# A change to a kernel

A Trainium2 kernel in raw Bass. Each change is traced through the code before it is run; then its result is given, and at the end why.

## The inputs

From the reference program:

~~~python
D_MODEL = 1024
BATCH = 1
SEQ = 256
DEPTH = 2
N_MIXERS = 2
ALPHA = (2 * DEPTH) ** 0.25
BETA = (8 * DEPTH) ** -0.25
CHUNK = 64
LN_EPS = 1e-5
NEG_BIG = -1e30
GLA_HEADS = 4
GLA_DK = D_MODEL // 2
GLA_DV = D_MODEL
GLA_RANK = 16
GLA_TEMP = 16.0
GLA_IN = 2 * GLA_DK + 2 * GLA_DV + GLA_RANK
MLSTM_HEADS = 4
MLSTM_DH = D_MODEL // MLSTM_HEADS
CONV_W = 4
MLSTM_IN = 4 * D_MODEL + 2 * MLSTM_HEADS
N_EXPERTS = 16
N_GROUPS = 4
TOP_K = 2
D_FF = D_MODEL // 2
N_GLA_LAYERS = (DEPTH + 1) // 2
N_MLSTM_LAYERS = DEPTH // 2
HEAD_DIM = 64
A_Q_HEADS = 8
A_KV_HEADS = 2
B_GROUPS = ((128, 1), (512, 4), (2048, 16))
B_HEADS = 4
N_B = len(B_GROUPS)
D_FF_2 = 4 * D_MODEL
GRID_W = 64
ROPE_THETA = 10000.0
Q_BLOCK = 128
EPS = 1e-6
A_Q_W = A_Q_HEADS * HEAD_DIM
A_KV_W = A_KV_HEADS * HEAD_DIM
B_W = B_HEADS * HEAD_DIM
IN_SIZES = [A_Q_W, A_KV_W, A_KV_W] + [B_W] * (3 * N_B) + [D_MODEL, D_MODEL]
IN_W = sum(IN_SIZES)
IN_SPLITS = [int(v) for v in np.cumsum(IN_SIZES)[:-1]]
def setup_inputs(seed=0):
    out = dict(first_inputs(seed))
    for name, value in second_inputs(seed + 1).items():
        if name != "x":
            out[name + "_2"] = value
    return out
def setup_inputs(seed=0):
    import zlib
    import numpy as np
    out = dict(_drawn_inputs(seed))
    spreads = {}
    factors = {'gla_b_gate': 2.864,
     'gla_norm_g': 4.01,
     'mlstm_conv_b': 8.0,
     'mlstm_norm_g': 5.806,
     'g_mix_2': 4.83,
     'q_norm_a_2': 8.0,
     'k_norm_a_2': 8.0,
     'q_norm_b_2': 8.0,
     'k_norm_b_2': 8.0}
    for name, (base, spread) in spreads.items():
        noise = np.random.default_rng([zlib.crc32(name.encode()), seed]).standard_normal(out[name].shape)
        drawn = base * np.exp(spread * noise) if base else spread * noise
        out[name] = __import__('jax').numpy.asarray(drawn.astype(out[name].dtype))
    for name, factor in factors.items():
        out[name] = (out[name] * factor).astype(out[name].dtype)
    return out
~~~

## The kernel

This version passes the check below. Parts that the changes do not touch are left out, as marked.

~~~python
import concourse.bass as bass
from concourse import mybir
from contextlib import ExitStack
import numpy as np
F32 = mybir.dt.float32
F32R = mybir.dt.float32r
I32 = mybir.dt.int32
ALU = mybir.AluOpType
ACT = mybir.ActivationFunctionType
AX = mybir.AxisListType
MUL, ADD, SUB, MAX, MIN, NOP = ALU.mult, ALU.add, ALU.subtract, ALU.max, ALU.min, ALU.bypass
ALPHA = float(4 ** 0.25)
# ... lines 13 to 41 left out
        kind, c, half = self.events[self.at]
# ... lines 43 to 113 left out
    place, before, turn, uses = [], [], [], {}
# ... lines 115 to 378 left out
SEGS = [([(0, 8, 0)], []), ([(0, 2, 1), (128, 4, 2)], [(384, 2, 0)]), ([(0, 4, 3)], [(256, 4, 128)]),
# ... lines 380 to 497 left out
def two_block_kernel(nc, D, out, small):
    ctx = ExitStack()
    with ctx:
        def sb(name, shape, dt=F32):
            return ctx.enter_context(nc.sbuf_tensor(name, shape, dt))
        count, at, S = {}, {}, {}
        def signal(kind):
            if kind not in S:
                S[kind] = ctx.enter_context(nc.semaphore(f"s_{kind}"))
            return S[kind]
        def to(kind, *name):
            count[kind] = count.get(kind, 0) + 1
            if name:
                at[name] = (signal(kind), count[kind])
            return signal(kind), 1
# ... lines 513 to 541 left out
        X = sb("X", [128, 2, 1024])
        XLO = sb("XLO", [128, 2, 1024], F32R)
        ACC = sb("ACC", [128, 2048])
        AR = sb("AR", [128, NA])
        AF = nc.alloc_sbuf_tensor_at("AF", [128, NA], F32R, offset=nc.sbuf_base - 4 * NA)
        T2 = sb("T2", [128, 4104], F32R)
        TF = nc.alloc_sbuf_tensor_at("TF", [128, 4096], F32, offset=nc.sbuf_base - 4 * 4104)
        TH = T2[:, 0:2048].rearrange("p (k i) -> p k i", k=8)
        TL = T2[:, 2048:4096].rearrange("p (k i) -> p k i", k=8)
        TMH = T2[:, 8:2056].rearrange("p (k i) -> p k i", k=8)
        TML = T2[:, 2056:4104].rearrange("p (k i) -> p k i", k=8)
# ... lines 553 to 559 stand in the diff
            ap = (AR if dt is None else AF)[:, o:o + n]
            if len(shape) == 1:
                return ap
            names = "abcdef"[:len(shape)]
# ... lines 564 to 577 left out
        place, before, turn, uses = places(chunks, [s for i in range(2) for s in small["spare"][i]])
# ... lines 579 to 589 left out
        def emptied(c):
            if chunks[c][0] == "ada":
                return [("ada", c)]
            two = [unit_of[c, half] for half in range(2)]
            kept = [("used", u) for u, n in two if n is None]
            split = [("lo", n) for u, n in two if n is not None]
# ... lines 596 to 627 left out
        class moe_mem:
# ... lines 629 to 640 left out
            aff, gate = tiny("m_aff", 32), tiny("m_gate", 32)
# ... lines 642 to 645 left out
            og = tiny("m_og", 32)
            fg, fh, fy = ar(4096, 4, 256), ar(5120, 1024), ar(6144, 2, 1024)
        class mlstm_mem:
# ... lines 649 to 653 left out
            fg, it, th, z, q, lf = (tiny(f"l_{n}", 8, 2) for n in ("fg", "it", "th", "z", "q", "lf"))
# ... lines 655 to 697 left out
        def tensor_program(e):
# ... lines 699 to 701 left out
            def mm(o, l, r, a, z):
                return e.matmul(o, l, r, start=a, stop=z, skip_group_check=True)
# ... lines 704 to 719 left out
            def block_a(name, job, kt, xs, th, tl, freed_by, x=None):
                n, i, u = job
                per = 8 // kt
                m = 2 * n + i
                if i == 0:
                    take(name, n)
                p = PS[bank[name, n]]
                o = p[:, 256 * i:256 * i + 256]
                if u == 0:
                    n0 = plan.units[u][2]
                    w.wait_ge(*after("hi", n0))
                    for k in range(kt):
                        if k % 2 == 0:
                            w.wait_ge(*after(*xs[k // 2]))
                        mm(o, hi[n0][:, 128 * k:128 * k + 128], th[:, k, :], k == 0, False)
                        mm(o, hi[n0][:, 128 * k:128 * k + 128], tl[:, k, :], False, False)
                    w.wait_ge(*after("lo", n0))
                    for k in range(kt):
                        ins = mm(o, lo[n0][:, 128 * k:128 * k + 128], th[:, k, :], False, k == kt - 1)
                else:
                    h, l = unit(u)
                for k in range(kt if u else 0):
                    if k % 2 == 0:
                        w.wait_ge(*after(*xs[k // 2]))
                    c = 128 * (kt * (m % per) + k)
                    if l is None:
                        ins = mm(o, h[:, c:c + 128], x[:, k, :], k == 0, k == kt - 1)
                        continue
                    mm(o, h[:, c:c + 128], th[:, k, :], k == 0, False)
                    mm(o, h[:, c:c + 128], tl[:, k, :], False, False)
                    ins = mm(o, l[:, c:c + 128], th[:, k, :], False, k == kt - 1)
                if m % per == per - 1:
                    ins.then_inc(*to("unit", "used", u))
                    if i:
                        also((name, n), ("used", u))
                elif i:
                    ins.then_inc(*to("tile", name, n))
                if i:
                    give((name, n), *freed_by)
            def block_b(name, job, kt, xs, th, tl, freed_by):
                n, gs, us = job
                if gs[0] == 0:
                    take(name, n, 0)
                    take(name, n, 1)
                ends = gs[-1] == kt // 2 - 1
                got = []
                for u in us:
                    got.append(unit(u))
                if n == 0 and gs[0] == 0 and xs[0][0] in ("ln_split", "rms_split"):
                    (h, l), = got
                    w.wait_ge(*after(xs[0][0].replace("split", "hi"), *xs[0][1:]))
                    for t in range(2):
                        for k in range(2):
                            mm(PS[bank[name, 0, t]][:, :], th[:, k, 128 * t:128 * t + 128], h[:, HALF[k]], k == 0, False)
                            mm(PS[bank[name, 0, t]][:, :], th[:, k, 128 * t:128 * t + 128], l[:, HALF[k]], False, False)
                    w.wait_ge(*after(*xs[0]))
                    for t in range(2):
                        for k in range(2):
                            ins = mm(PS[bank[name, 0, t]][:, :], tl[:, k, 128 * t:128 * t + 128], h[:, HALF[k]], False, False)
                    ins.then_inc(*to("unit", "used", us[0]))
                    return
                for t in range(2):
                    o = PS[bank[name, n, t]][:, :]
                    def rows(x, k):
                        return x[:, k, 128 * t:128 * t + 128]
                    for g, u, (h, l) in zip(gs, us, got):
                        w.wait_ge(*after(*xs[g]))
                        for j in range(2):
                            k, c = 2 * g + j, slice(512 * j, 512 * j + 512)
                            mm(o, rows(th, k), h[:, c], k == 0, False)
                            mm(o, rows(th, k), l[:, c], False, False)
                            ins = mm(o, rows(tl, k), h[:, c], False, k == kt - 1)
                        if t:
                            ins.then_inc(*to("unit", "used", u))
                    if t == 0 and ends:
                        ins.then_inc(*to("tile", name, n, 0))
                if ends:
                    also((name, n, 1), ("used", us[-1]))
                    for t in range(2):
                        give((name, n, t), *freed_by, n, t)
# ... lines 800 to 853 left out
                give(("heads", i, g), "heads_lo", i, g)
            def gla():
                m = gla_mem
                xs = [("xs", g) for g in range(4)]
# ... lines 858 to 868 stand in the diff
                        route(0, a[0])
                    elif what == "glr":
                        p = take("glr")
                        glr = VE["glr"].rearrange("p (k r) -> p k r", k=8)
# ... lines 873 to 875 left out
                        for k in range(8):
                            ins = mm(p[0:16, 0:256], glr[:, k, :], F[:, k, :], k == 0, k == 7)
# ... lines 878 to 913 left out
                    elif what == "values":
# ... lines 915 to 917 left out
                        for n in range(2):
                            w.wait_ge(*after("v_out", n, 1))
# ... lines 920 to 1089 left out
            def full_tensor(i):
# ... lines 1091 to 1100 left out
                for x in range(16):
# ... lines 1102 to 1105 left out
                    for n in range(2):
                        for f in range(4):
                            for k in range(8):
                                c = 1024 * (k // 2 % 2) + 512 * (k % 2) + 128 * f
                                ins = mm(spare[2 * n + f // 2][:, 256 * (f % 2):256 * (f % 2) + 256],
                                         raw[2 * n + k // 4][:, c:c + 128], F[:, k, :], k == 0, k == 7)
# ... lines 1112 to 1125 left out
            def mlstm():
                m = mlstm_mem
                xs = [("ln_split", 1, g) for g in range(4)]
                heads = [("heads_lo", 1, g) for g in range(4)]
# ... lines 1130 to 1140 stand in the diff
                        route(1, a[0])
                    elif what == "g_rows":
                        p = take("g_rows")
                        mg = VE["mgate"].rearrange("p (k e) -> p k e", k=8)
                        w.wait_ge(*after("ln_split", 1, 3))
                        for k in range(8):
                            ins = mm(p[0:8, 0:256], mg[:, k, :], F[:, k, :], k == 0, k == 7)
# ... lines 1148 to 1197 left out
                    elif what == "values":
# ... lines 1199 to 1204 left out
                        for n in range(2):
                            w.wait_ge(*after("v_out1", n, 1))
# ... lines 1207 to 1229 left out
            def modulate(l, blk, sums, first):
                src = block_mem.XN
                for what, *a in walk_rms(feed, sums, first):
                    if what == "sum_turn":
                        sum_turn(a[0])
                    elif what == "rms_turn":
# ... lines 1236 to 1239 left out
                        turn_columns("rms", src, a[0], l, blk)
# ... lines 1241 to 1247 left out
            def attention(l, sums):
                m = block_mem
                xs = [("rms_split", l, 0, g) for g in range(4)]
                pairs = [first for n in range(6) for first in [sum(h for q in SEGS[:n] for _, h, _ in q[0]) // 2]]
                tile_of = {}
                for n, (qk, _) in enumerate(SEGS):
                    for x in range(sum(h for _, h, _ in qk) // 2):
# ... lines 1255 to 1263 stand in the diff
                    elif what == "ba":
                        block_a(f"ba{l}", a, 4, [("heads_o", l, 1), ("heads_o", l, 3)], m.OH, m.OL, ("a_out", l, a[0]))
                    elif what == "o":
                        block_b(f"o_{l}", a, 8, [("mixed", l, g) for g in range(4)], TH, TL, ("x_mid", l))
# ... lines 1268 to 1280 left out
                    elif what == "score":
                        two = (2 * a[0], 2 * a[0] + 1)
                        _, n, of, qs, ks, _, g = SETS[two[0]]
                        for j in two:
# ... lines 1285 to 1288 left out
                        for q in range(2):
                            keys = slice(128 * q, 128 * q + 128) if len(qs) > 1 else slice(0, 256)
                            for x, (qp, kp) in enumerate(zip(qs, ks)):
                                for s, j in enumerate(two):
# ... lines 1293 to 1297 left out
                        for j in two:
# ... lines 1299 to 1309 left out
                    elif what == "value":
                        two = (2 * a[0], 2 * a[0] + 1)
                        i, n, of, *_ = SETS[two[0]]
# ... lines 1313 to 1316 left out
                        for j in two:
# ... lines 1318 to 1321 left out
                        if n:
                            for k in range(2):
                                for q in range(2):
                                    for s, j in enumerate(two):
# ... lines 1326 to 1328 left out
                        else:
                            for k in range(2):
                                for s, j in enumerate(two):
# ... lines 1332 to 1334 left out
                        ins.then_inc(*to("tile", "value", l, two[1]))
                        also(("value", l, two[0]), ("value", l, two[1]))
# ... lines 1337 to 1342 left out
            def feed_forward(l, sums):
                m = block_mem
                def down(i, x, t, n, h, lw):
# ... lines 1346 to 1348 left out
                    mm(o, rh, lw[:, HALF[n]], False, False)
                    return mm(o, rl, h[:, HALF[n]], False, k == 31)
                for what, *a in walk_ff(feed, sums):
                    if what == "up":
                        i, xs, us = a
                        if xs[0] == 0:
# ... lines 1355 to 1358 left out
                            got.append(unit(u))
                        for g in range(4):
                            w.wait_ge(*after("rms_hi" if i == 0 else "rms_split", l, 2, g))
                            for x, u, (h, lw) in zip(xs, us, got):
                                o = p[:, 256 * x:256 * x + 256]
                                for k in (2 * g, 2 * g + 1):
                                    c = slice(128 * k, 128 * k + 128)
                                    mm(o, h[:, c], TMH[:, k, :], k == 0 and x == xs[0], False)
                                    if i:
                                        mm(o, h[:, c], TML[:, k, :], False, False)
                                    ins = mm(o, lw[:, c], TMH[:, k, :], False, i > 0 and k == 7)
                                if i and g == 3:
                                    ins.then_inc(*to("unit", "used", u))
                            if i == 0:
                                w.wait_ge(*after("rms_split", l, 2, g))
                                for x, u, (h, lw) in zip(xs, us, got):
                                    o = p[:, 256 * x:256 * x + 256]
                                    for k in (2 * g, 2 * g + 1):
                                        ins = mm(o, h[:, 128 * k:128 * k + 128], TML[:, k, :], False, k == 7)
                                    if g == 3:
                                        ins.then_inc(*to("unit", "used", u))
                        also(("ff_up", l, i), ("used", us[-1]))
                        if xs[-1]:
                            give(("ff_up", l, i), "relu", l, i)
                    elif what == "down":
                        i, x, u = a
# ... lines 1385 to 1388 left out
                        h, lw = unit(u)
                        w.wait_ge(*after("square_lo", l, i))
                        for n in range(2):
                            for t in range(2):
                                ins = down(i, x, t, n, h, lw)
# ... lines 1394 to 1424 left out
        def scalar_program(e):
            w = Waits(e)
            feed = Feed(chunks, stops)
            def hi_part(n):
# ... lines 1429 to 1437 left out
                e.activation(hi[n % NC][:, :], raw[place[c]][:, 1024 * half:1024 * half + 1024],
                             ACT.Copy).then_inc(*to("hi", "hi", n))
            def sum_row(key):
                w.wait_ge(*after("sum_up", key))
                e.activation(sum_mem(key), PS[bank["sum_up", key]][:, :], ACT.Copy).then_inc(*to("tile_out", "sum_row", key))
            def column(kind, name, g, scale, bias):
                w.wait_ge(*after(kind + "_turn", *name, 2 * g))
                p, f = turned(PS[bank[(kind + "_turn", *name, 2 * g)]], 2 * g, kind, name)
                e.activation(f, p, ACT.Identity, scale=scale[:, 2 * g:2 * g + 1],
                             bias=bias[:, 2 * g:2 * g + 1]).then_inc(*to("column", kind + "_col", *name, 2 * g))
            def column_hi(kind, name, g):
                two = slice(2 * g, 2 * g + 2)
                w.wait_ge(*after(kind + "_col", *name, 2 * g))
                w.wait_ge(*after(kind + "_col", *name, 2 * g + 1))
                e.activation(parts_of(kind, name)[0][:, two, :], F[:, two, :], ACT.Copy).then_inc(*to("column", kind + "_hi", *name, g))
            rs, nb = tiny("ln_rs", 2), tiny("ln_nb", 2)
            def layer_norm(q, turned):
                gain, shift, _ = norm_mem(q)
                for what, *a in walk_ln(feed, turned):
                    if what == "hi":
                        hi_part(a[0])
                    elif what == "ln_rows":
# ... lines 1460 to 1463 left out
                    elif what == "ln_turn":
                        column("ln", (q,), a[0], gain, shift)
# ... lines 1466 to 1477 left out
            def turn_heads(i, g):
                p = PS[bank["heads", i, g]]
                w.wait_ge(*after("heads", i, g))
                for k in range(2):
                    kt = 2 * g + k
                    ins = e.activation(TH[:, kt, :], p[:, 256 * k:256 * k + 256], ACT.Copy,
                                       scale=halfg[:, 8 * i + kt:8 * i + kt + 1])
                ins.then_inc(*to("column", "heads_hi", i, g))
            def gla():
                m = gla_mem
                for what, *a in walk_gla(feed):
                    if what == "hi":
                        hi_part(a[0])
# ... lines 1491 to 1497 stand in the diff
                        e.activation(m.GL[0:16, :], PS[bank["glr",]][0:16, 0:256], ACT.Copy).then_inc(*to("tile_out", "gl"))
                    elif what == "constants":
                        w.wait_ge(*after("vec"))
                        e.activation(tiny("c_th", 8), VE["c"], ACT.Tanh, scale=0.5).then_inc(*to("func", "c_tanh"))
                        w.wait_ge(*after("cst"))
                        e.activation(IDR[:, :], ident, ACT.Copy).then_inc(*to("func", "ident_r"))
# ... lines 1504 to 1512 left out
                    elif what == "cum":
                        for hp in range(2):
                            w.wait_ge(*after("cum", hp))
                            e.activation(m.BT[:, 2 * hp:2 * hp + 2, :],
                                         PS[bank["cum", hp]][:, :].rearrange("p (h i) -> p h i", h=2),
                                         ACT.Copy).then_inc(*to("tile_out", "b_cum", hp))
# ... lines 1519 to 1527 left out
                    elif what == "qk_out":
                        n = a[0]
                        w.wait_ge(*after("qk", n))
                        dst = (m.QT if n < 2 else m.KT)[:, 2 * (n % 2):2 * (n % 2) + 2, :]
                        e.activation(dst, PS[bank["qk", n]][:, :].rearrange("p (h i) -> p h i", h=2), ACT.Copy,
                                     scale=128 ** -0.5 if n < 2 else 1.0).then_inc(*to("tile_out", "qk_out", n))
                    elif what == "v_out":
# ... lines 1535 to 1537 left out
                        e.activation(m.VV[:, t, HALF[n]], PS[bank["v", n, t]][:, :],
                                     ACT.Copy).then_inc(*to("tile_out", "v_out", n, t))
                    elif what == "r_out":
# ... lines 1541 to 1548 left out
            def moe(i):
                m = moe_mem
                gain, shift, _ = norm_mem(2 * i)
                for what, *a in walk_moe(feed, (0, i)):
                    if what == "hi":
                        hi_part(a[0])
                    elif what == "ln_turn":
                        g = a[0]
                        w.wait_ge(*after("ln_turn", 2 * i, g))
                        e.activation(F[:, 2 * g:2 * g + 2, :], PS[bank["ln_turn", 2 * i, g]][:, :].rearrange("p (k i) -> p k i", k=2),
                                     ACT.Copy).then_inc(*to("column", "ln_col", 2 * i, g))
# ... lines 1560 to 1567 left out
                    elif what == "x_hi":
                        n = a[0]
                        for t in range(2):
                            w.wait_ge(*after("ln_row", 2 * i, t, n))
                            e.activation(m.XH[:, t, HALF[n]], X[:, t, HALF[n]], ACT.Copy).then_inc(*to("func", "x_hi", i, t, n))
                    elif what == "router":
                        w.wait_ge(*after("router", i))
                        e.activation(m.RG, PS[bank["router", i]][:, 0:256], ACT.Copy).then_inc(*to("tile_out", "router_rows", i))
# ... lines 1576 to 1578 left out
                    elif what == "constants":
                        e.activation(m.AI, ident, ACT.Copy, scale=ALPHA).then_inc(*to("func", "alpha", i))
                        b0 = small["cst"][0]["before"][0]
                        e.activation(m.BO, cst[:, b0:b0 + 256], ACT.Copy).then_inc(*to("func", "before", i))
# ... lines 1583 to 1592 left out
                    elif what == "maps":
# ... lines 1594 to 1597 left out
                        e.activation(m.PTR[x % 2], PS[bank["maps", i, x]][:, 0:256], ACT.Copy).then_inc(*to("tile_out", "map", i, x))
# ... lines 1599 to 1604 left out
                    elif what == "turn":
# ... lines 1606 to 1609 left out
                        e.activation(m.G2[x % 2].rearrange("p f e s -> p (f e s)"), PS[bank["turn", i, x]][:, :],
                                     ACT.Copy).then_inc(*to("tile_out", "turned", i, x))
# ... lines 1612 to 1629 left out
            def full_scalar(i):
# ... lines 1631 to 1633 left out
                for k in range(8):
                    v.wait_ge(*after("f_turn", i, k))
                    e.activation(F[:, k, :], PS[spare[k % 4]][:, 0:256], ACT.Copy).then_inc(*to(f"full_func{i}", "f_xt", i, k))
# ... lines 1637 to 1644 left out
            def mlstm():
                m = mlstm_mem
                cw, cb = VE["conv_w"].rearrange("p (j m) -> p j m", j=4), VE["conv_b"]
                for what, *a in walk_mlstm(feed):
# ... lines 1649 to 1654 left out
                    elif what == "log_f" and a[0] == 0:
                        w.wait_ge(*after("f_abs"))
                        e.activation(m.th, m.th, ACT.Tanh, scale=0.5).then_inc(*to("func", "f_tanh"))
# ... lines 1658 to 1663 left out
                    elif what == "v_out":
                        n, t = a
                        w.wait_ge(*after("v1", n, t))
                        e.activation(m.VV[:, t, HALF[n]], PS[bank["v1", n, t]][:, :],
                                     ACT.Copy).then_inc(*to("tile_out", "v_out1", n, t))
                    elif what == "qk_out":
                        n = a[0]
                        w.wait_ge(*after("qk1", n))
# ... lines 1672 to 1676 left out
                        w.wait_ge(*after("conv", n))
# ... lines 1678 to 1681 left out
                    elif what == "og_out":
                        n, t = a
                        w.wait_ge(*after("og", n, t))
                        w.wait_ge(*after("conv_silu", 7))
                        e.activation(m.SO[:, t, HALF[n]], PS[bank["og", n, t]][:, :], ACT.Tanh,
                                     scale=0.5).then_inc(*to("tile_out", "og_out", n, t))
# ... lines 1688 to 1697 left out
            def modulate(l, blk, sums, first):
# ... lines 1699 to 1701 left out
                for what, *a in walk_rms(feed, sums, first):
# ... lines 1703 to 1706 left out
                    elif what == "rms":
                        w.wait_ge(*after("rms", l, blk))
# ... lines 1709 to 1716 left out
            def attention(l, sums):
                m = block_mem
                for what, *a in walk_attention(feed, sums):
                    if what == "hi":
                        hi_part(a[0])
                    elif what == "qkv_out":
                        n, t = a
                        qk, vs = SEGS[n]
                        wide = sum(h for _, h, _ in qk) * 64
                        p = PS[bank[f"qkv{l}", n, t]]
                        w.wait_ge(*after(f"qkv{l}", n, t))
                        for c, h, o in vs:
                            e.activation(m.VB[:, t, o:o + 64 * h], p[:, c:c + 64 * h],
                                         ACT.Copy).then_inc(*to("tile_out", "qkv_v", l, n, t))
# ... lines 1731 to 1733 left out
                        e.activation(m.ST[n % 2][:, t, 0:wide], p[:, 0:wide], ACT.Copy).then_inc(*to("tile_out", "qk_raw", l, n, t))
                        e.activation(m.SQ[n % 2][:, t, 0:wide], p[:, 0:wide],
                                     ACT.Square).then_inc(*to("tile_out", "qkv_out", l, n, t))
                    elif what == "qk_turn":
# ... lines 1738 to 1740 left out
                        for p0 in range(0, np_, 2):
# ... lines 1742 to 1744 left out
                            e.activation(m.QK[:, first + p0:first + p0 + of, :],
                                         p[:, 0:256 * of].rearrange("p (k i) -> p k i", k=of),
                                         ACT.Copy).then_inc(*to("tile_out", "qk_t", l, n, p0 // 2))
                    elif what == "gate_out":
                        n = a[0]
                        w.wait_ge(*after(f"gate{l}", n))
                        w.wait_ge(*after("rope_sum", l, 5))
                        w.wait_ge(*after("tables", l))
                        e.activation(m.GA[:, 2 * n:2 * n + 2, :], PS[bank[f"gate{l}", n]][:, :].rearrange("p (k i) -> p k i", k=2),
                                     ACT.Tanh, scale=0.5).then_inc(*to("tile_out", "gate_out", l, n))
# ... lines 1755 to 1775 left out
                    elif what == "probs":
                        for j in (2 * a[0], 2 * a[0] + 1):
# ... lines 1778 to 1780 left out
                            e.activation(m.PTT[j % 6], PS[bank["probs", l, j]][:, :].rearrange("p (k i) -> p k i", k=2),
                                         ACT.Copy).then_inc(*to("tile_out", "probs_t", l, j))
                    elif what == "value":
# ... lines 1784 to 1786 left out
                        if n == of - 1:
                            tile = x if kind == "a" else 4 + x
                            w.wait_ge(*after("value", l, j))
                            e.activation(m.OH[:, tile, :], PS[bank["value", l, i // 2]][:, 0:256],
                                         ACT.Copy).then_inc(*to("tile_out", "heads_o_hi", l, tile))
                    elif what == "ba_out":
                        n = a[0]
                        w.wait_ge(*after("mix", l, n))
                        e.activation(by_half(TH[:, 2 * n:2 * n + 2, :]), halves(m.GA[:, 8 + 2 * n:10 + 2 * n, :]), ACT.Copy,
                                     scale=0.5).then_inc(*to("column", "mixed_hi", l, n))
# ... lines 1797 to 1805 left out
            def spread_out(l, which, n):
                w.wait_ge(*after("spread", l, which, n))
                e.activation(block_mem.GT[:, which, HALF[n]], PS[bank["spread", l, which, n]][:, :],
                             ACT.Copy).then_inc(*to("tile_out", "spread_out", l, which, n))
            def feed_forward(l, sums):
                m = block_mem
                for what, *a in walk_ff(feed, sums):
                    if what == "hi":
                        hi_part(a[0])
                    elif what == "up_out":
# ... lines 1816 to 1823 left out
                        e.activation(m.RH[i % 2], m.RR[i % 2].rearrange("p (w i) -> p w i", w=2),
                                     ACT.Copy).then_inc(*to("func", "square_hi", l, i))
# ... lines 1826 to 1847 left out
        def vector_program(e):
# ... lines 1849 to 1855 left out
            def lo_part(n):
# ... lines 1857 to 1859 left out
                tt(lo[n % NC][:, :], r, hi[n % NC][:, :], SUB).then_inc(*to("lo", "lo", n))
# ... lines 1861 to 1894 left out
            def rsqrt(o, x, n, two, by=1.0):
                y, p = two[:, 0:n], two[:, n:2 * n]
# ... lines 1897 to 1916 left out
            def column(kind, name, g, scale, shift):
                kt = 2 * g + 1
                w.wait_ge(*after(kind + "_turn", *name, kt))
                p, f = turned(PS[bank[(kind + "_turn", *name, kt)]], kt, kind, name)
                ts(f, p, scale[:, kt:kt + 1], shift[:, kt:kt + 1], MUL,
                   ADD).then_inc(*to("v_column", kind + "_col", *name, kt))
            def column_lo(kind, name, g):
                two = slice(2 * g, 2 * g + 2)
                w.wait_ge(*after(kind + "_hi", *name, g))
                th, tl = parts_of(kind, name)
                tt(tl[:, two, :], F[:, two, :], th[:, two, :], SUB).then_inc(*to("v_split", kind + "_split", *name, g))
            mv, rs, nb = tiny("ln_mv", 4, 2), tiny("ln_rs", 2), tiny("ln_nb", 2)
            def ln_x(q, t, s):
                gb = norm_mem(q)[2]
                if s:
                    w.wait_ge(*last("row_out"))
                else:
# ... lines 1934 to 1942 left out
                else:
                    for n in range(2):
                        if s == 0:
                            stt(X[:, t, HALF[n]], PS[bank["y", 1, t, n]][:, :], mv[:, t, 0:1], gb[:, HALF[n]], SUB,
# ... lines 1947 to 1959 left out
            def layer_norm(q, turned):
                gain, shift, gb = norm_mem(q)
                for what, *a in walk_ln(feed, turned):
# ... lines 1963 to 1967 left out
                    elif what == "ln_rows":
                        for n in range(2):
                            ts(LN_XN[:, 0, HALF[n]], PS[bank["y", 0, 0, n]][:, :], mv[:, 0, 0:1], rs[:, 0:1], SUB,
# ... lines 1971 to 1973 left out
                    elif what == "ln_turn":
                        column("ln", (q,), a[0], gain, shift)
# ... lines 1976 to 2023 left out
            def turn_heads(i, g):
                w.wait_ge(*after("heads_hi", i, g))
                for k in range(2):
                    kt = 2 * g + k
                    ins = stt(TL[:, kt, :], PS[bank["heads", i, g]][:, 256 * k:256 * k + 256],
                              halfg[:, 8 * i + kt:8 * i + kt + 1], TH[:, kt, :], MUL, SUB)
                ins.then_inc(*to("v_split", "heads_lo", i, g))
            def mix_out(i, n, t):
# ... lines 2032 to 2037 left out
                stt(z, z, ALPHA, PS[bank[f"o{i}", n, t]][:, :], MUL, ADD).then_inc(*to("v_out", "o_out", i, n, t))
                w.wait_ge(*last("v_out"))
                stats(t, n, z)
            def gla():
                m = gla_mem
                def gated(n, t):
                    w.wait_ge(*after("normed", 0, n, t))
                    w.wait_ge(*after("r_out", n, t))
                    y = m.YN[:, t, HALF[n]]
                    tt(y, y, m.SR[:, t, HALF[n]], MUL).then_inc(*to("gated", "gated", 0, n, t))
                for what, *a in walk_gla(feed):
                    common(what, a)
# ... lines 2050 to 2056 stand in the diff
                        stt(u, tiny("c_th", 8), 1.0, VE["c"], ADD, MUL).then_inc(*to("step"))
                        w.wait_ge(*last("step"))
                        ts(c_act, u, 0.5, None, MUL, NOP).then_inc(*to("step", "c_act"))
                        ts(halfg, vec[:, g0:g0 + 16], 0.5, None, MUL, NOP).then_inc(*to("step", "halfg"))
                    elif what == "soft":
                        w.wait_ge(*after("log1p"))
                        for q in range(2):
                            stt(m.LB[:, q, :], PS[bank["z", q]][:, :], 0.0, m.LA[:, q, :], MIN,
                                SUB).then_inc(*to("v_out", "log_a", q))
                    elif what == "decay":
                        w.wait_ge(*after("b_cum", 1))
                        tt(m.E3c[:, :, 0:3, :], m.BC[:, :, 0:3, 63:64].broadcast_to([128, 4, 3, 64]), m.BC[:, :, 0:3, :],
                           SUB).then_inc(*to("decay", "b_rest"))
                    elif what == "q_e":
                        w.wait_ge(*after("e_b"))
                        w.wait_ge(*after("qk_out", 3))
# ... lines 2073 to 2087 left out
                    elif what == "scores":
# ... lines 2089 to 2091 left out
                        tt(m.PM[:, h, :], PS[bank["scores0", h]][:, 0:384], C["tri3"], MUL).then_inc(*to("v_out", "masked", h))
                    elif what == "r_out":
# ... lines 2094 to 2096 left out
                        stt(o, o, 1.0, PS[bank["r", n, t]][:, :], ADD, MUL).then_inc(*to("v_out", "r_out", n, t))
# ... lines 2098 to 2112 left out
            def moe(i):
# ... lines 2114 to 2118 left out
                def ranks(x, n, o, more):
                    xs = x.rearrange("p (g e) -> p g e", e=n)
# ... lines 2121 to 2124 left out
                    tt(x4, xs.unsqueeze(2).broadcast_to(shape), xs.unsqueeze(3).broadcast_to(shape),
                       SUB).then_inc(*to("step"))
# ... lines 2127 to 2131 left out
                for what, *a in walk_moe(feed, (0, i)):
# ... lines 2133 to 2146 left out
                    elif what == "ranks":
                        ranks(m.aff, 4, m.rk, 8)
                        stt(m.gate, m.rk, 2.0, m.aff, ALU.is_lt, MUL).then_inc(*to("step"))
                        w.wait_ge(*last("step"))
                        e.tensor_reduce(m.gs, grouped["gate"], AX.X, ADD).then_inc(*to("step"))
# ... lines 2152 to 2156 left out
                    elif what == "x_lo":
                        t, n = a
                        w.wait_ge(*after("x_hi", i, t, n))
                        tt(m.XL[:, t, HALF[n]], X[:, t, HALF[n]], m.XH[:, t, HALF[n]], SUB).then_inc(*to("v_split", "x_lo", i, t, n))
# ... lines 2161 to 2173 left out
                    elif what == "gather" and a[0] == 0 and a[1] % 2:
# ... lines 2175 to 2180 left out
                        ins.then_inc(*to("v_out", "gathered", i, 0, kk))
                    elif what == "gates":
# ... lines 2183 to 2186 left out
                        tt(grouped["gate"], grouped["gate"], own, MUL).then_inc(*to("step"))
# ... lines 2188 to 2194 left out
                        e.tensor_copy(m.ghl[:, :, 0], m.gate).then_inc(*to("step"))
                        w.wait_ge(*last("step"))
                        tt(m.ghl[:, :, 1], m.gate, m.ghl[:, :, 0], SUB).then_inc(*to("step", "gates", i))
# ... lines 2198 to 2215 left out
                    elif what == "y":
# ... lines 2217 to 2219 left out
                        stt(m.YL[:, HALF[n]], PS[bank["down", i, x, n]][:, :], m.GS[:, x:x + 1], m.YH[:, HALF[n]],
                            MUL, SUB).then_inc(*to("v_out", "y_lo", i, x, n))
# ... lines 2222 to 2233 left out
            def full_vector(i):
# ... lines 2235 to 2238 left out
                stt(m.og, m.pm, 64.0, m.gate, ALU.is_gt, MUL).then_inc(*to(f"full_x{i}", "f_x", i))
# ... lines 2240 to 2259 left out
            def mlstm():
# ... lines 2261 to 2263 left out
                def gated(n, t):
                    w.wait_ge(*after("normed", 1, n, t))
                    w.wait_ge(*after("og_out", n, t))
                    y = m.YN[:, t, HALF[n]]
                    stt(y, m.SO[:, t, HALF[n]], 1.0, y, ADD, MUL).then_inc(*to("gated", "gated", 1, n, t))
                for what, *a in walk_mlstm(feed):
# ... lines 2270 to 2275 left out
                    elif what == "log_f" and a[0] == 0:
                        w.wait_ge(*last("step"))
                        stt(m.th, m.fg, -1.0, m.fg, MUL, MAX).then_inc(*to("step", "f_abs"))
                        w.wait_ge(*after("f_tanh"))
                        ts(m.z, m.th, 3.0, None, ADD, NOP).then_inc(*to("step"))
                        w.wait_ge(*last("step"))
                        e.reciprocal(m.z, m.z).then_inc(*to("step"))
                        ts(m.th, m.th, -1.0, 1.0, MUL, ADD).then_inc(*to("step"))
                        w.wait_ge(*last("step"))
                        tt(m.th, m.th, m.z, MUL).then_inc(*to("step"))
                        w.wait_ge(*last("step"))
                        tt(m.z, m.th, m.th, MUL).then_inc(*to("step"))
                    elif what == "log_f":
# ... lines 2289 to 2294 left out
                        stt(m.q, m.q, 1.0, m.th, ADD, MUL).then_inc(*to("step"))
# ... lines 2296 to 2299 left out
                    elif what == "f_cum":
# ... lines 2301 to 2304 left out
                        tt(m.aj, m.it, m.bc, SUB).then_inc(*to("step", "a_j"))
# ... lines 2306 to 2321 left out
                    elif what == "p_logits":
# ... lines 2323 to 2329 left out
                        ins.then_inc(*to("v_out", "p_logit", hp))
                    elif what == "p_mask":
                        w.wait_ge(*after("p_exp"))
                        tt(m.PT, m.PT, C["tri3"].unsqueeze(1).broadcast_to([128, 4, 384]), MUL).then_inc(*to("v_out", "p_masked"))
                    elif what == "qk_out":
                        n = a[0]
                        w.wait_ge(*after("conv0", n))
                        for j in (1, 2, 3):
                            for x in range(2):
                                mt = 2 * n + x
                                o = m.CV[:, mt, j:256]
                                sem, value = last("conv")
                                if j > 1:
                                    w.wait_ge(sem, value - 1)
                                stt(o, PS[bank["qk1", n]][:, 256 * x:256 * x + 256 - j], cw[:, 3 - j, mt:mt + 1], o, MUL,
                                    ADD).then_inc(*to("conv", "conv", n))
# ... lines 2346 to 2383 left out
            def modulate(l, blk, sums, first):
                m = block_mem
                ss, rms, scg = tiny("b_ss", 2), tiny("b_rs", 2), tiny("b_scg", 8)
# ... lines 2387 to 2422 left out
            def attention(l, sums):
# ... lines 2424 to 2469 left out
                for what, *a in walk_attention(feed, sums):
                    common(what, a)
                    if what[0:4] == "rope":
                        n = a[0]
                        par, qk = n % 2, SEGS[n][0]
# ... lines 2475 to 2528 left out
                               m.OH[:, tile, :], SUB).then_inc(*to("v_split", "heads_o", l, tile))
# ... lines 2530 to 2892 left out
    ins = {k: np.asarray(v) for k, v in inputs.items()}
# ... lines 2894 to 2898 left out
~~~

## The check

Each version is built for the chip and then run in the instruction-level simulator with its race detector on. The run must end, and the outputs must be finite and agree with the reference within bounds. A version can fail by a data race, a semaphore race, a deadlock, NaN or inf, wrong values, a read of memory that it has not written, or a refusal by the build. The simulator fills memory that was never written with NaN and refuses most reads of bytes that still belong to an earlier tile. The race detector takes semaphore waits and drains, with what follows from them, as order. Queue order serves between TensorE's matmuls and transposes, except in the row-tile case below; on another engine it does not order a compute instruction's write after an earlier compute instruction's read, whatever the distance. It also counts as data races, when nothing orders them, two engines on one PSUM bank and 32-partition quadrant, reads included; two matmuls from different row tiles of one tiling mode into one bank and quadrant; and two Pool instructions in which different Q7 cores both read or both write the same 16 partitions, the cores being counted from each operand's start partition. A wait on an engine's compute instruction covers its earlier compute instructions. Most reads of SBUF or PSUM bytes last written under another tensor's name are refused, padding included.

## Change 1, to the kernel above

~~~diff
--- before.py
+++ after.py
@@ -553,7 +553,7 @@
         F = sb("F", [128, 8, 256])
         FR = nc.alloc_sbuf_tensor_at("FR", [128, 2048], F32R, offset=nc.sbuf_base - 4 * 2048)
         def parts_of(kind, name):
-            return (TMH, TML) if kind == "rms" and name[1] == 2 else (TH, TL)
+            return TMH, TML
         def ar(o, *shape, dt=None):
             n = int(np.prod(shape))
             assert o + n <= NA
@@ -858,11 +858,11 @@
                 heads = [("heads_lo", 0, g) for g in range(4)]
                 for what, *a in walk_gla(feed):
                     if what == "qk":
-                        block_a("qk", a, 8, xs, TH, TL, ("qk_out", a[0]))
+                        block_a("qk", a, 8, xs, TMH, TML, ("qk_out", a[0]))
                     elif what == "v":
-                        block_b("v", a, 8, xs, TH, TL, ("v_out",))
+                        block_b("v", a, 8, xs, TMH, TML, ("v_out",))
                     elif what == "r":
-                        block_b("r", a, 8, xs, TH, TL, ("r_out",))
+                        block_b("r", a, 8, xs, TMH, TML, ("r_out",))
                     elif what == "o":
                         block_b("o0", a, 8, heads, TH, TL, ("o_out", 0))
                     elif what == "route":
@@ -1130,11 +1130,11 @@
                 causal, one = C["tri3"][:, 0:128], C["ones"][:, 0:1]
                 for what, *a in walk_mlstm(feed):
                     if what == "v":
-                        block_b("v1", a, 8, xs, TH, TL, ("v_out1",))
+                        block_b("v1", a, 8, xs, TMH, TML, ("v_out1",))
                     elif what == "qk":
-                        block_a("qk1", a, 8, xs, TH, TL, ("conv", a[0]), F)
+                        block_a("qk1", a, 8, xs, TMH, TML, ("conv", a[0]), F)
                     elif what == "og":
-                        block_b("og", a, 8, xs, TH, TL, ("og_out",))
+                        block_b("og", a, 8, xs, TMH, TML, ("og_out",))
                     elif what == "o":
                         block_b("o1", a, 8, heads, TH, TL, ("o_out", 1))
                     elif what == "route":
@@ -1255,9 +1255,9 @@
                         tile_of[pairs[n] + x] = (n, x // 2)
                 for what, *a in walk_attention(feed, sums):
                     if what == "qkv":
-                        block_b(f"qkv{l}", a, 8, xs, TH, TL, ("qkv_out", l))
+                        block_b(f"qkv{l}", a, 8, xs, TMH, TML, ("qkv_out", l))
                     elif what == "gate":
-                        block_a(f"gate{l}", a, 8, xs, TH, TL, ("gate_out", l, a[0]))
+                        block_a(f"gate{l}", a, 8, xs, TMH, TML, ("gate_out", l, a[0]))
                     elif what == "bb":
                         block_a(f"bb{l}", a, 2, [("heads_o", l, 5)], m.OH[:, 4:6, :], m.OL[:, 4:6, :],
                                 ("b_out", l, a[0]))
@@ -1491,7 +1491,7 @@
                     elif what == "xs":
                         two = slice(2 * a[0], 2 * a[0] + 2)
                         w.wait_ge(*after("x_t", a[0] // 2))
-                        e.activation(TH[:, two, :], F[:, two, :], ACT.Copy).then_inc(*to("column", "xs_hi", a[0]))
+                        e.activation(TMH[:, two, :], F[:, two, :], ACT.Copy).then_inc(*to("column", "xs_hi", a[0]))
                     elif what == "glr":
                         w.wait_ge(*after("glr"))
                         w.wait_ge(*after("gl_one"))
@@ -2050,7 +2050,7 @@
                     if what == "xs":
                         two = slice(2 * a[0], 2 * a[0] + 2)
                         w.wait_ge(*after("xs_hi", a[0]))
-                        tt(TL[:, two, :], F[:, two, :], TH[:, two, :], SUB).then_inc(*to("v_split", "xs", a[0]))
+                        tt(TML[:, two, :], F[:, two, :], TMH[:, two, :], SUB).then_inc(*to("v_split", "xs", a[0]))
                     elif what == "constants":
                         u, g0 = tiny("c_u", 8), small["vec"][0]["gla_g"][0]
                         w.wait_ge(*after("c_tanh"))
~~~

### Trace

1. The hunks in order.
- `parts_of` now returns `TMH, TML` for every kind and name; before, only kind "rms" with `name[1] == 2` did.
- gla tensor: "qk", "v" and "r" read `TMH, TML`; "o" keeps `TH, TL`.
- mlstm tensor: "v", "qk" and "og" read `TMH, TML`; "o" keeps `TH, TL`. "qk" still passes `F` as `x`.
- attention tensor: "qkv" and "gate" read `TMH, TML`; "ba", "bb" and "o" are unchanged.
- gla scalar "xs" writes `TMH[:, two, :]`.
- gla vector "xs" writes `TML` and reads `TMH`.
No semaphore, PSUM bank, count or shape changes, and no allocation grows.

2. Columns. `T2` is `[128, 4104]`. `TMH = T2[:, 8:2056]` and `TML = T2[:, 2056:4104]` are 2048 columns each, so `(k i)` with k=8 gives i=256. TMH tile 0 is 8:264, tile 3 is 776:1032 and tile 7 is 1800:2056. TML tile 0 is 2056:2312 and tile 7 ends at 4104, exactly the tensor's end. TMH and TML do not meet. TMH tile 7 does share columns 2048:2056 with `TL[:, 0, 0:8]`, and TML tile 0 lies in TL tiles 0 and 1. Mixed use of the two views is therefore the thing to test.

3. Legality. Eight F32R columns are 32 bytes, so the start is element aligned, which is what the Trainium skill's SBUF page demands of an operand. Partitions, engines and dtypes are as before, and the feed-forward already uses these views as matmul operands in `mm(o, h[:, c], TMH[:, k, :], ...)`. The build has nothing new to refuse on these lines.

4. gla xs. ScalarE for a[0]=0 writes TMH 8:520, for 1 writes 520:1032, and for 3 writes 1544:2056, each incrementing "xs_hi". VectorE waits `after("xs_hi", a[0])`, reads the same TMH slice and writes TML 2056:2568 for 0 and 3592:4104 for 3, then increments ("xs", g). PE waits `after(*xs[k // 2])` or `after(*xs[g])` and reads tiles 2g and 2g+1 of both views. Does ScalarE writing group 1 touch what PE reads for group 0? 520:1032 against 8:520 is disjoint. Does the last TMH write reach TML group 0? It stops at 2056, where TML begins. Every byte read in "qk", "v" and "r" has a writer in this phase, columns 4096:4104 included.

5. gla heads. `turn_heads` writes TH after `w.wait_ge(*after("heads", i, g))`, then VectorE writes TL after `after("heads_hi", i, g)`. Suspicion: the first TL write, 2048:2560, lands on TMH tile 7's last 8 columns and on TML tiles 0 and 1. Could a matmul still be reading them? Each complete "qk", "v" or "r" product reads all eight tiles of its stationary or moving view. In the passing version such a product needed every TH and TL tile intact too, so none could follow the first heads write on the PE queue. The walk is unchanged. The wait on the PE's "heads" increment covers its earlier instructions, and VectorE inherits that through "heads_hi". For write after write, ScalarE's older TMH write precedes its own "heads_hi" increment, on which VectorE waits, so columns 2048:2056 are ordered.
The "o" product waits ("heads_lo", 0, g) and reads TH and TL tiles 2g and 2g+1, all in the old view and all freshly written. Writes for g=1, at 512:1024 and 2560:3072, stay clear of the reads for g=0.

6. ln for q=1. `column_hi` waits for both "ln_col" entries of the group. Those come from columns that waited on "ln_turn", a PE instruction following the "o0" products, so old readers of TH and TL are finished before TMH is overwritten. Does the TMH group 3 write touch TL bytes still being read by "o0"? Its ln_turn wait sits behind all of them. `column_lo` takes both views from the same `parts_of` call and waits "ln_hi".
The early path in `block_b` waits "ln_hi" for group 0, reads `th[:, k, ...]` as TMH, then waits ("ln_split", 1, 0) before `tl`. Both now name the shifted views, matching the writer. Middle group g=2: hi 1032:1544, lo 3080:3592, the same columns that PE reads.

7. mlstm "qk". With `l is None` the product takes `x[:, k, :]`, which is F and was not moved; otherwise TMH and TML. For u == 0 the branch reads the passed `th` and `tl`. Both agree with the ln writer. "g_rows" reads F only. The heads phase after it repeats step 5 with i=1.

8. attention, blk 0. The "rms" columns wait on "rms_turn"; hi and lo now go to TMH and TML. "qkv" waits "rms_hi" for the first part and "rms_split" otherwise; it and "gate" read the same views. No printed consumer of blk 0's split still names TH or TL. Blk 2's `parts_of` result is what it was, so "up" is untouched.

9. The mixed result. ScalarE "ba_out" writes `TH[:, 2n:2n+2, :]` after ("mix", l, n), and "o" reads TH and TL through ("mixed", l, g). Question: does a "gate" product still read TMH when n=0 writes 0:512? Each gate product reads all eight tiles, so the passing version had to have every one finished before the very first mixed write, including TH tiles 0 and 1. Shifting the view changes which eight columns are touched, but not the set of instructions that must be finished. The VectorE mixed-low lines are left out; they were not altered, and "o" still reads TL, so they remain a pair. The new 2048:2056 overlap between gate reads and the first TL write falls under the same finish.

10. The next phase. After "o_", blk 2 wrote TMH over TH before the change too. For the next layer's blk 0, TMH replaces TMH after "up"; the turn of that norm is on PE behind the earlier products. The shift from ff back to attention no longer crosses views at all.

11. TF. It covers 0:4096 of the same bytes in another name. Its users are left out. Columns 4096:4104 have only the T2 name. A reader through TF of columns 0:8 or 2048:2056 cannot be tested from the printed lines, and neither can an unseen reader of TH in the gla, mlstm or blk 0 phases. The stored scratch behind `LN_XN` is likewise not printed.

12. Weighing. The printed producers and consumers move in matched sets: xs, ln_split for q=1, and rms_split for blk 0. Heads and mixed stay in the old view on both sides. The riskiest new access is VectorE's first heads write to `TL[:, 0, :]`, which overlaps TMH tile 7; it is closed by `w.wait_ge(*after("heads_hi", i, g))` behind ScalarE's `w.wait_ge(*after("heads", i, g))`. What remains is an unseen alias or reader. The forecast is that the version passes.

Verdict before the run: it passes the check (chance of passing: 85 in 100).

### Result

The version failed with a data race.

~~~text
RaceCondition: Single-core race (core 0)
WRITE(T2) without proper synchronization with prior op READ(T2) which is PE instruction #445, but this WRITE is only synchronized with PE instructions through #430.
Prior Instruction I-6968 :  PE Matmult out=[dt.float32@ps6_set:[[512, 128], [1, 512]]] in=[dt.float32r@lo3_set+512:[[1024, 128], [1, 512]], dt.float32r@T2_set+1928:[[4104, 128], [1, 128]]] start_tensor_calc=False stop_tensor_calc=False tile_size=(128, 128) tile_position=(0, 0) 
Current Instruction I-3191 : DVE TensorScalarPtr wait:S[s_column]>=5 out=[dt.float32r@T2_set+2048:[[4104, 128], [1, 256]]] in=[dt.float32@ps0_set:[[512, 128], [1, 256]], dt.float32@TINY_set+36:[[688, 128], [1, 1]], dt.float32r@T2_set:[[4104, 128], [1, 256]]] op0=AluOpType.mult reverse0=False op1=AluOpType.subtract reverse1=False apply_transpose=False is_tensor_scalar_addr=False is_scalar_tensor_tensor=True is_tensor_tensor_scan=False negate_second_output=False 
~~~

## Trying a fix

The message's writer is VectorE's `turn_heads` for i=0, g=0, k=0: `TL[:, 0, :]`, columns 2048:2304, with column count 5 after four "xs_hi". The earlier reader, PE #445, takes 1928:2056: rows 128:256 of TMH tile 7, in `mm(o, rows(th, k), l[:, c], False, False)` with t=1, likely of "r". The wait reaches only PE #430. Step 5 is wrong: `block_b` takes its groups `gs` job by job, and `gated` needs only one half n, so heads group 0 can precede a late job on tile 7. Formerly that job touched no group-0 tile. The `parts_of` unification left heads in TH/TL while the projection operands moved; "og" with i=1 has the same slip. Heads must use the shifted views on both sides, restoring tile-by-tile separation without another wait.

~~~diff
--- before.py
+++ after.py
@@ -865,5 +865,5 @@
                         block_b("r", a, 8, xs, TMH, TML, ("r_out",))
                     elif what == "o":
-                        block_b("o0", a, 8, heads, TH, TL, ("o_out", 0))
+                        block_b("o0", a, 8, heads, TMH, TML, ("o_out", 0))
                     elif what == "route":
                         route(0, a[0])
@@ -1137,5 +1137,5 @@
                         block_b("og", a, 8, xs, TMH, TML, ("og_out",))
                     elif what == "o":
-                        block_b("o1", a, 8, heads, TH, TL, ("o_out", 1))
+                        block_b("o1", a, 8, heads, TMH, TML, ("o_out", 1))
                     elif what == "route":
                         route(1, a[0])
@@ -1481,5 +1481,5 @@
                 for k in range(2):
                     kt = 2 * g + k
-                    ins = e.activation(TH[:, kt, :], p[:, 256 * k:256 * k + 256], ACT.Copy,
+                    ins = e.activation(TMH[:, kt, :], p[:, 256 * k:256 * k + 256], ACT.Copy,
                                        scale=halfg[:, 8 * i + kt:8 * i + kt + 1])
                 ins.then_inc(*to("column", "heads_hi", i, g))
@@ -2026,6 +2026,6 @@
                 for k in range(2):
                     kt = 2 * g + k
-                    ins = stt(TL[:, kt, :], PS[bank["heads", i, g]][:, 256 * k:256 * k + 256],
-                              halfg[:, 8 * i + kt:8 * i + kt + 1], TH[:, kt, :], MUL, SUB)
+                    ins = stt(TML[:, kt, :], PS[bank["heads", i, g]][:, 256 * k:256 * k + 256],
+                              halfg[:, 8 * i + kt:8 * i + kt + 1], TMH[:, kt, :], MUL, SUB)
                 ins.then_inc(*to("v_split", "heads_lo", i, g))
             def mix_out(i, n, t):
~~~

Heads group g now overwrites only tiles 2g and 2g+1 of the shifted views, the same tile relation as in the passing kernel, so TML tile 0 no longer meets TMH tile 7. Both heads phases and "o0", "o1" move together; no count or allocation changes. The mixed result keeps TH/TL, where every gate product needs all eight tiles beforehand. An unprinted TF user or TH reader remains the main risk, and a small one. Chance of passing: 86 in 100.

The patched version passed the check.

The run confirms that one shifted layout for heads and projections cures the race; nothing was run on a chip. The patch adds no wait and keeps the whole change; the mixed result stays in the old views. The try misnames one tile: TML tile 0 never met TMH tile 7; TL tile 0 did, and heads no longer write it. That "r" is the reader, how `gated` leads to heads group 0, and which groups one job holds rest on left-out lines, and "og" was not tested alone. `parts_of` did not set off this race: `TMH, TML` passed to `block_b` in `gla` did, with `TMH[:, two, :]` in "xs" as the matching write.

## Why change 1 failed

Tile-by-tile reuse of a buffer, where a write waits only for the reads of its own group, is sound only if that write does not meet the reads of a later group, because the wait on a PE result does not cover matmuls issued after it. Two layouts can break this, as here. Before the change TH tile 7 ended at column 2048, exactly where TL tile 0 began, so writing group 0 could not reach group 3.

A chip would be exposed too: the overview page of the Trainium skill calls unsynchronised access to the same memory by independent engines a real hazard.

The trace in hindsight. Step 5 found the overlap, 2048:2056, and then closed it on a false inference. It is true that "Each complete "qk", "v" or "r" product reads all eight tiles", but it does not follow that no part of one could come after the first heads write. `n, gs, us = job`, `if gs[0] == 0` and `ends = gs[-1] == kt // 2 - 1` show that one product can be spread over calls by group. Writing group 0 then requires only that group 0 reads are over, so the passing code proved less than was claimed. The question to put was whether group 3 could follow ("heads", 0, 0) on PE.

The wait through "heads_hi" does cover PE's earlier instructions, as stated, but step 12 used it for a read issued afterwards. Step 7 repeats step 5 for i = 1, where "og" also goes through `block_b`; that close is unfounded too, though no run tested it alone. Step 9 differs for "gate": `block_a` reads all eight tiles in one call, and the patched version passed with the mixed result still in TH and TL.

To carry over. When a change shifts one of two views of a buffer that is reused group by group, intersect each early group's write with the late groups' reads in the other view, and, where they meet, check that the wait before the write covers those later matmuls; a wait on one PE result covers, of PE's instructions, only that one and what PE issued before it.
